# A change to a kernel

A Trainium2 kernel in Tile. Each change is traced through the code before it is run; then its result is given, and at the end why.

## The inputs

From the reference program:

~~~python
D_MODEL = 1024
BATCH = 1
SEQ = 1024
DEPTH = 2
GRID_W = 64
ROPE_THETA = 10000.0
Q_BLOCK = 128
RMS_EPS = 1e-6
LN_EPS = 1e-5
HEAD_DIM = 64
GQA_Q_HEADS = 8
GQA_KV_HEADS = 2
GQA_GROUP = GQA_Q_HEADS // GQA_KV_HEADS
GQA_WIDTH = GQA_Q_HEADS * HEAD_DIM
HY_WIDTH = 256
HY_EMB = 33
HY_FILTER_HIDDEN = 64
HY_FAST_DECAY = 0.3
HY_SLOW_DECAY = 1.5
HY_TARGET = 1e-2
MLA_HEADS = 4
MLA_Q_RANK = 256
MLA_KV_RANK = 128
MLA_NOPE = 64
MLA_ROPE = 32
MLA_V = 64
MLA_WIDTH = MLA_HEADS * MLA_V
D_MIX = GQA_WIDTH + HY_WIDTH + MLA_WIDTH
IN_SIZES = (GQA_WIDTH, GQA_KV_HEADS * HEAD_DIM, GQA_KV_HEADS * HEAD_DIM,
            3 * HY_WIDTH, MLA_Q_RANK, MLA_KV_RANK, MLA_ROPE)
D_IN = sum(IN_SIZES)
IN_SPLITS = tuple(int(s) for s in np.cumsum(IN_SIZES)[:-1])
N_MEM = 256
MEM_HEADS = 4
MEM_HEAD_DIM = D_MODEL // MEM_HEADS
N_EXPERTS = 16
EC_FACTOR = 2
EXPERT_FF = 512
DN_ALPHA = (2 * DEPTH) ** 0.25
DN_BETA = (8 * DEPTH) ** -0.25
~~~

The reference program's inputs, by name, type and shape:

~~~text
x: float32 [1, 1024, 1024]
mem: float32 [1, 256, 1024]
w_in: float32 [2, 1024, 1952]
gqa_q_norm: float32 [2, 64]
gqa_k_norm: float32 [2, 64]
hy_conv_w: float32 [2, 3, 768]
hy_conv_b: float32 [2, 768]
hy_w1: float32 [2, 33, 64]
hy_b1: float32 [2, 64]
hy_w2: float32 [2, 64, 64]
hy_b2: float32 [2, 64]
hy_w3: float32 [2, 64, 64]
hy_b3: float32 [2, 64]
hy_wout: float32 [2, 64, 512]
hy_freq: float32 [2, 64]
hy_decay: float32 [2, 2, 256]
hy_bias: float32 [2, 256]
mla_q_norm: float32 [2, 256]
mla_w_uq: float32 [2, 256, 384]
mla_kv_norm: float32 [2, 128]
mla_w_ukv: float32 [2, 128, 512]
w_o: float32 [2, 1024, 1024]
ln1_g: float32 [2, 1024]
ln1_b: float32 [2, 1024]
xa_wq: float32 [2, 1024, 1024]
xa_wkv: float32 [2, 1024, 2048]
xa_wo: float32 [2, 1024, 1024]
ln2_g: float32 [2, 1024]
ln2_b: float32 [2, 1024]
moe_router: float32 [2, 1024, 16]
moe_w_gate: float32 [2, 16, 1024, 512]
moe_w_up: float32 [2, 16, 1024, 512]
moe_w_down: float32 [2, 16, 512, 1024]
ln3_g: float32 [2, 1024]
ln3_b: float32 [2, 1024]
~~~

## The kernel

This version passes the check below. Parts that the changes do not touch are left out, as marked.

~~~python
import math
from contextlib import ExitStack
import numpy as np
import concourse.bacc as bacc
import concourse.bass as bass
import concourse.tile as tile
from concourse import mybir
from concourse.bass_utils import run_bass_kernel_spmd
F32 = mybir.dt.float32
F32R = mybir.dt.float32r
BF16 = mybir.dt.bfloat16
U32 = mybir.dt.uint32
AF = mybir.ActivationFunctionType
OP = mybir.AluOpType
AX = mybir.AxisListType
D = 1024
N = 1024
DEPTH = 2
NT = 8
NE = 16
CAP = 128
ALPHA = (2 * DEPTH) ** 0.25
C_COLS = 416
MLA_SCALE = 96 ** -0.5
XA_SCALE = 256 ** -0.5
NA = 41
MANUAL = {mybir.EngineType.PE, mybir.EngineType.Activation, mybir.EngineType.DVE}
SPLIT = lambda e: 3 if e < 8 else 4
TAIL = 88
ML0 = 1
FM = 14
AT0 = 14
HYP = lambda n: n > 2 and n % 3
UC = 1
UG = 3
EM = 8
TK = lambda t: (9, 10, 0, 6)
BG = lambda t, i: t < 7 or i < 9
BGL = (4, 2, 5, 0)
LS = lambda per, t: False
SPP = lambda j: "p" if j == 3 else "v"
BATCH = ((0, 4), (4, 2))
LASTN = 2
TL = lambda t: "v"
LN3 = (6, 4, 4, 3)
DEEP = lambda e: 37
TP = 0
MV1 = 1
PJ = (14, 15, 16, 17, 18)
GB = (88, 93)
MEMX = {94: 2, 95: 3, 96: 3}
WL = (0, 0, 2, 2)
PLC = (14, 2)
RS = 94
QW = 1
QT0 = 1
VS3 = 1
PS = 97
WG = {9: 2, 10: 2}
R4 = 4
ST = lambda nc: nc.scalar
YB = 1
EARLY = {4: 1, 5: 2, 6: 2, 7: 6, 8: 5}
FWD = ((0, 2), (4, 6), (1, 3), (5, 7))
INV = ((0, 4), (2, 6), (1, 7), (5, 3))
def rope_tables(dim):
    row = np.repeat(np.arange(N // 64), 64).astype(np.float32)
    col = np.tile(np.arange(64), N // 64).astype(np.float32)
    r = dim // 2
    inv = (np.float32(10000.0) ** (-(np.arange(r // 2, dtype=np.float32) * np.float32(2.0) / np.float32(r)))).astype(np.float32)
    c, s = [], []
    for pos in (row, col):
        ang = (pos[:, None] * inv[None, :]).astype(np.float32).astype(np.float64)
        c += [np.cos(ang), np.cos(ang)]
        s += [-np.sin(ang), np.sin(ang)]
    return np.concatenate(c, 1).astype(np.float32), np.concatenate(s, 1).astype(np.float32)
def shape_constants():
    out = {"k_ident": np.eye(128, dtype=np.float32)}
    c, s = rope_tables(64)
    out["k_rope64"] = np.stack([c, s], 1)
    c, s = rope_tables(32)
    out["k_rope32"] = np.stack([c, s], 1)
    t = np.linspace(0.0, 1.0, N, dtype=np.float32)
    fb = np.linspace(1e-4, 15.0, 16, dtype=np.float32)
    w = (np.float32(2.0 * math.pi) * np.arange(N, dtype=np.float32) / np.float32(N)).astype(np.float32)
    ang = (fb[None, :] * w[:, None]).astype(np.float32).astype(np.float64)
    feats = np.concatenate([t[:, None], np.cos(ang), -np.sin(ang)], 1).astype(np.float32)
    perm = np.concatenate([np.arange(r, N, 8) for r in range(8)])
    out["k_feats"] = np.ascontiguousarray(feats[perm].T)
    out["k_tneg"] = np.ascontiguousarray(-t[perm].reshape(8, 128).T)
    i = np.arange(128)
    out["k_tri"] = np.stack([(i[:, None] <= i[None, :]), np.ones((128, 128), bool)]).astype(np.float32)
# ... lines 93 to 96 left out
    for r in range(8):
        th = np.pi * np.outer(8 * m + r, 2 * m + 1) / 2048
        cs.append(np.stack([np.cos(th), np.sin(th)]))
# ... lines 100 to 106 left out
class Weight:
# ... lines 108 to 111 left out
    def get(self):
        if self.parts is None:
            h = self.net.big(self.shape, F32R, name=self.name + "h")
            lo = self.net.big(self.shape, F32R, name=self.name + "l")
            self.net.split(h, lo, self.raw, self.le)
            self.parts = h, lo
        return self.parts
class Net:
    def __init__(self, ctx, tc, A, taps=None):
        self.tc, self.nc, self.A, self.taps = tc, tc.nc, A, taps
        self.cp = ctx.enter_context(tc.tile_pool(name="cp", bufs=1))
# ... lines 123 to 126 left out
        self.dp = ctx.enter_context(tc.tile_pool(name="dp", bufs=1, space=bass.MemoryType.DRAM))
        self.flip = 0
    def big(self, shape=(128, 1024), dt=F32, name="a"):
        return self.ap.tile(list(shape), dt, tag="A", name=name)
# ... lines 131 to 136 left out
    def psT(self, shape=(128, 512)):
        return self.ps.tile(list(shape), F32, tag="T", name="T", bufs=2)
    def psO(self, shape=(128, 512)):
        return self.ps.tile(list(shape), F32, tag="O", name="O", bufs=2)
# ... lines 141 to 161 left out
    def consts(self):
        nc, cp, A = self.nc, self.cp, self.A
# ... lines 164 to 176 left out
        self.ud = self.dp.tile([7, 128, 1024], F32, name="ud")
        self.fd = [self.dp.tile([4, 128, 1024], F32, name=f"fd{l}") for l in range(DEPTH)]
    def tables(self):
        nc, cp, A = self.nc, self.cp, self.A
# ... lines 181 to 198 left out
    def to_T(self, T, pair, xs):
        H, L = T
        hf, p = divmod(pair, 2)
        for jp in range(4):
            if p == 0:
                H[hf][jp] = self.big((128, 2, 512), F32R, name="xh")
                L[hf][jp] = self.big((128, 2, 512), F32R, name="xl")
            pt = self.psT((128, 2, 2, 128))
            for j2 in range(2):
                for i in range(2):
                    j = 2 * jp + j2
                    self.nc.tensor.transpose(pt[:, j2, i, :], xs[i][:, j * 128:(j + 1) * 128], self.ident)
            d = slice(p * 256, p * 256 + 256)
            self.split(H[hf][jp][:, :, d], L[hf][jp][:, :, d], pt.rearrange("p a b c -> p a (b c)"))
            yield
    @staticmethod
    def tok(T, t, k):
        return T[t // 4][k // 2][:, k % 2, (t % 4) * 128:(t % 4) * 128 + 128]
    @staticmethod
    def half(T, hf, k):
        return T[hf][k // 2][:, k % 2, :]
    def rms_rope(self, P, nt, nh, cs, up="p"):
# ... lines 221 to 226 left out
        nc.vector.reduce_sum(ss, sq.rearrange("p t h d -> p (t h) d"), axis=AX.X)
# ... lines 228 to 248 left out
    def rope_gain(self, l):
        nc, A = self.nc, self.A
# ... lines 251 to 253 left out
        for nm, key in (("rq", "gqa_q_norm"), ("rk", "gqa_k_norm")):
# ... lines 255 to 257 left out
            gs.append(g)
# ... lines 259 to 261 left out
        for g in gs:
# ... lines 263 to 268 left out
            res.append(t)
        yield res
    def in_proj(self, l, T, fill=iter(())):
        nc, A = self.nc, self.A
        XH, XL = T
        W = A["w_in"][l]
# ... lines 275 to 278 left out
        def go(ws, P, t, ks=range(8)):
            per = 8 // len(ws)
            for k in ks:
                h, lo = ws[k // per].get()
# ... lines 283 to 286 left out
        cw = self.cp.tile([128, 6, 4], F32, name="cw", tag="cw")
# ... lines 288 to 297 left out
        for w in wl:
            w.get()
            yield
        for t in range(NT):
            if t in (4, 6):
                load_u(t // 2 - 2)
            if t == NT - 1:
                wus[0].get()
            P = self.psO()
            for k in range(0, 8, 2):
                go(wl, P[:, :416], t, (k, k + 1))
                next(fill, None)
# ... lines 310 to 314 left out
            for i, (a, n) in enumerate(((0, 256), (256, 128))):
# ... lines 316 to 318 left out
            for i, (a, n, g) in enumerate(((0, 256, gq), (256, 128, gk))):
# ... lines 320 to 325 left out
        late = []
# ... lines 327 to 337 left out
        for n, c in enumerate(order):
# ... lines 339 to 344 left out
            if n == 5:
                for w in wkv:
                    w.get()
            wh, wl = wus.pop(n).get()
            P = self.psS()
            for k in range(8):
                if k % 2 == 0:
                    next(latent, None)
                if k == UC and late:
                    conv(*late.pop())
                if k == UG and n < 5:
                    wus[n + 1].get()
# ... lines 357 to 362 left out
            late.append((c, P))
            yield
        conv(*late.pop())
        drain(latent)
# ... lines 367 to 395 left out
        def q_turn(t, st):
# ... lines 397 to 403 left out
            self.QS.append(q)
        held = {}
        for n in range(NT + 5):
            parts = iter(())
            m = n - 3
            if m >= 0:
                parts = (kv_turn if m < 2 else q_turn)(m if m < 2 else m - 2, held.pop(m))
            if n < 2:
# ... lines 412 to 414 left out
                for w in wq[2 * n:2 * n + 2]:
                    w.get()
            elif n < NT + 2:
# ... lines 418 to 422 left out
            drain(parts)
            m = n - 2
            if 0 <= m < NT + 2:
                held[m] = (kv_split if m < 2 else q_split)(m if m < 2 else m - 2, held[m])
            if n < NT + 2:
# ... lines 428 to 439 left out
            eng.tensor_tensor(y5[:, :, :, b, :], x5[:, :, :, 1 - b, :],
                                    s5[:, :, :, b, :].to_broadcast([128, nh, 2, 8]), OP.mult)
        eng.tensor_tensor(dst, t1, t2, OP.add)
    def mix_dst(self, f, *halves):
        j, r = divmod(f, 128)
        for hf in halves:
            if self.mix[hf][j // 2] is None:
                self.mix[hf][j // 2] = self.big((128, 2, 512), name="mix")
        return r, j
    def scores(self, passes):
        S = self.psS()
        for n, (a, b) in enumerate(passes):
            for hf in range(2):
                self.nc.tensor.matmul(S[:, hf * 512:hf * 512 + 512], a, b[hf],
                                      start=n == 0, stop=n == len(passes) - 1)
        nm = self.sml(1, "nm")
        self.nc.vector.tensor_reduce(nm, S, axis=AX.X, op=OP.max, negate=True)
        return S, nm
    def exps(self, S, nm, den):
        E = self.big(name="E")
        self.nc.scalar.activation(E, S, AF.Exp, bias=nm, scale=1.0, accum_out=den)
        return E
    def turn(self, P, PH, PL, i):
        for g in range(2):
            pt = self.psT((128, 4, 128))
            for k in range(4):
                kt = g * 4 + k
                self.nc.tensor.transpose(pt[:, k, :], P[:, kt * 128:(kt + 1) * 128], self.ident)
            d = slice(i * 128, i * 128 + 128)
            self.split(PH[g][:, :, d], PL[g][:, :, d], pt)
    def values(self, O, PH, PL, rd, V, half):
        nc = self.nc
        for k in range(4):
            kt = half * 4 + k
            v = V(kt)
            nc.tensor.matmul(O[:, :256], v, PH[half][:, k, :], start=kt == 0, stop=False)
            nc.tensor.matmul(O[:, :256], v, PL[half][:, k, :], start=False, stop=kt == 7)
        if half:
            for i in range(2):
                nc.tensor.transpose(O[0:64, 256 + i * 128:384 + i * 128], rd[:, i:i + 1].to_broadcast([128, 64]), self.ident)
    def put(self, O, tp, f):
        nc = self.nc
        r, j = self.mix_dst(f, tp // 2)
        hf, p = divmod(tp, 2)
        s = slice(r, r + 64)
        lo = self.tp.tile([128, 3, 256], F32, tag="olo", name="olo", bufs=2)
        nc.scalar.activation(lo[s, 0], O[64:128, 0:256], AF.Copy)
        nc.scalar.activation(lo[s, 1], O[0:64, 0:256], AF.Copy)
        nc.scalar.activation(lo[s, 2], O[0:64, 256:512], AF.Copy)
        nc.gpsimd.tensor_tensor(lo[s, 0], lo[s, 0], lo[s, 1], OP.add)
        nc.gpsimd.tensor_tensor(self.mix[hf][j // 2][s, j % 2, p * 256:p * 256 + 256], lo[s, 0], lo[s, 2], OP.mult)
    def attention(self, n_pairs, pair, side, lead=3):
        its = [(n, i) for n in range(n_pairs) for i in range(2)]
        E, PT, den, O, late, out = {}, {}, {}, {}, [], []
        for n in range(len(its) + lead + 3):
            for q in out:
                tp, _, _, f = pair(q)
                self.put(O.pop(q), tp, f)
            out = []
            if late and late[0][1]:
                q = late[0][0]
                rd = self.sml(2, "rd")
                self.nc.vector.reciprocal(rd, den[q])
                den[q] = rd
            sc = None
            if n < len(its):
                p, i = its[n]
                tp, passes = pair(p)[:2]
                sc = self.scores(passes(tp * 2 + i))
            side(n, 0)
            m = n - lead
            if 0 <= m < len(its):
                p, i = its[m]
                if i == 0:
                    PT[p] = ([self.big((128, 4, 256), F32R, name="PH") for _ in range(2)],
                             [self.big((128, 4, 256), F32R, name="PL") for _ in range(2)])
                self.turn(E.pop(m), *PT[p], i)
            side(n, 1)
            if sc:
                p, i = its[n]
                if i == 0:
                    den[p] = self.sp.tile([128, 2], F32, tag="den", name="den", bufs=6)
                E[n] = self.exps(*sc, den[p][:, i:i + 1])
            if late:
                q, half = late.pop(0)
                if half == 0:
                    O[q] = self.psO()
                self.values(O[q], *PT[q], den[q], pair(q)[2], half)
                if half:
                    out.append(q)
                    del PT[q], den[q]
            if 0 <= m < len(its) and its[m][1]:
                late += [(its[m][0], 0), (its[m][0], 1)]
            side(n, 2)
            yield
    def gqa(self):
        def pair(tp, h):
            kv = h // 4
            def late():
                k = [[x[:, f * 512:f * 512 + 512] for f in range(2)] for x in self.KS[kv]]
                return (tp, lambda t: [(self.QS[t][:, h, :], k[0]), (self.QS[t][:, h, :], k[1])],
                        lambda kt: self.VS[kt // 4][:, kt % 4, kv, :], h * 64)
            return late
        return [pair(tp, h) for tp in range(4) for h in range(8)]
    def latents(self, l):
        nc, A = self.nc, self.A
        wq = Weight(self, A["mla_w_uq"][l].rearrange("(k p) n -> p k n", p=128), (128, 2, 384), "uq", "p")
        wk = Weight(self, A["mla_w_ukv"][l], (128, 512), "ukv", "p")
        made = {}
        def tiles(key, n, shape, name):
            if key not in made:
                made[key] = [self.big(shape, F32R, name=name) for _ in range(n)]
            return made[key]
        def spill(key, i, np=128):
            for j, x in enumerate(made.pop(key)):
                nc.sync.dma_start(self.ld[l][i + j][0:np], x.rearrange("p a b -> p (a b)" if len(x.shape) == 3 else "p a b c -> p (a b c)")[0:np].bitcast(F32))
        def unit(t):
            c = self.tp.tile([128, 416], F32, tag="m", name="c", bufs=3)
            nc.sync.dma_start(c, self.cd[l][t * 128:(t + 1) * 128, :])
            yield
# ... lines 560 to 568 left out
            (qh, ql), (kh, kl) = wq.get(), wk.get()
# ... lines 570 to 599 left out
        while n < NT or active:
# ... lines 601 to 603 left out
            if n < NT and len(active) < 3:
                active.append(unit(n))
# ... lines 606 to 660 left out
    def filter_mlp(self):
        nc, A = self.nc, self.A
# ... lines 663 to 665 left out
        for i, k in enumerate(("hy_freq", "hy_b1", "hy_b2", "hy_b3")):
# ... lines 667 to 675 left out
        for i in range(3):
# ... lines 677 to 682 left out
            yield from self.sin_reduced(h, P, par[:, 0:1], par[:, i + 1:i + 2])
# ... lines 684 to 703 left out
    def filter_spectra(self):
        nc, A = self.nc, self.A
        ws, decs = [], []
        for l in range(DEPTH):
# ... lines 708 to 713 left out
            ws.append(w)
            decs.append(dec)
# ... lines 716 to 724 left out
        for w in ws:
            hl = self.big((128, 2, 512), F32R, name="woh")
            self.split(hl[:, 0], hl[:, 1], w)
            wp.append(hl)
        order = [(r, l) for st in FWD for r in st for l in range(DEPTH)]
        es, ends = {}, []
        def decay(j):
            if j < len(order):
                r, l = order[j]
                es[j] = self.tmp(name="win")
                nc.scalar.activation(es[j], decs[l], AF.Exp, scale=tneg[:, r:r + 1])
        def window(j):
            r, l = order[j]
            a = slice(l * 64, l * 64 + 64)
            P, c = self.psO(), slice(r * 128, r * 128 + 128)
            nc.tensor.matmul(P, self.f3[l][:, c], wp[l][:, 0], start=True, stop=False)
            nc.tensor.matmul(P, self.f3[l][a, c], wp[l][a, 1], start=False, stop=True)
            e = es.pop(j)
            nc.vector.tensor_tensor(e, e, P, OP.mult)
            if r == 0:
                nc.vector.memset(e[0:1, 256:512], 0.0)
                nc.vector.tensor_tensor(e[0:1, 0:256], e[0:1, 0:256], bias[0:1, l, :], OP.add)
            pm = self.tmp(name="pm")
            nc.gpsimd.tensor_tensor(pm[:, 0:256], e[:, 0:256], e[:, 256:512], OP.add)
            nc.gpsimd.tensor_tensor(pm[:, 256:512], e[:, 0:256], e[:, 256:512], OP.subtract)
            hl = self.big((128, 2, 512), F32R, name="pmh")
            ends.append((hl[:, 0], hl[:, 1], pm))
            return hl
        def parts(n):
            while len(ends) > n:
                self.split(*ends.pop(0))
        def dft(r, l, i, tab, hl, U, V):
            P = self.psS((128, 4, 256))
            both = r % 4 > 0
            for cs in range(2):
                d = slice(0, 512) if both else slice(cs * 256, cs * 256 + 256)
                o = P[:, cs * 2:cs * 2 + 2, :].rearrange("p a c -> p (a c)")[:, d]
                self.mm3(o, tab[:, 0, i, cs, :], tab[:, 1, i, cs, :], hl[:, 0, d], hl[:, 1, d], True, True)
            nc.scalar.activation(U, P[:, 0::3, :], AF.Copy)
            if both:
                nc.vector.tensor_copy(V, P[:, 1:3, :])
        decay(0)
        yield
        sh = (128, 2, 2, 256)
        U, V = [[], []], [[], []]
        old = []
        for n in range(9):
            new = []
            for l in range(DEPTH):
                if n < 8:
                    new.append(window(2 * n + l))
                    parts(1)
                    decay(2 * n + l + 1)
                    yield
                elif l == 0:
                    parts(0)
                if n > 0:
                    r, i = order[2 * n - 2][0], (n - 1) % 2
                    if i == 0:
                        U[l].append(self.big(sh, name="X"))
                    if r in (2, 1, 5):
                        V[l].append(self.big(sh, name="X"))
                    dft(r, l, i, tab, old[l], U[l][-1][:, i], V[l][-1][:, int(r in (6, 3, 7))] if r % 4 else None)
                    yield
            old = new
            if n % 2 == 0 and n < 8:
                tab = nxt.pop()
                if n < 6:
                    nxt.append(self.table("k_dft", n // 2 + 1))
        for i, x in enumerate(U[1] + V[1]):
            nc.sync.dma_start(self.ud[i], x.rearrange("p a b c -> p (a b c)"))
        uv = dict(enumerate(U[0] + V[0]))
        del U, V, x
        for _ in self.filter_radix(0, uv.pop, nc.vector):
            yield
            yield
    def filter_later(self):
        def load(i):
            x = self.big((128, 2, 2, 256), name="X")
            self.nc.sync.dma_start(x, self.ud[i].rearrange("p (a b c) -> p a b c", a=2, b=2))
            return x
        xs = {i: load(i) for i in (2, 3)}
        def get(i):
            order = (2, 3, 5, 6, 0, 1, 4)
            for j in order[:min(7, order.index(i) + 3)]:
                if j not in xs:
                    xs[j] = load(j)
            x, xs[i] = xs[i], None
            return x
        yield from self.filter_radix(1, get, self.nc.vector)
    def filter_radix(self, l, get, eng):
        tt, sh = eng.tensor_tensor, (128, 2, 2, 256)
        def two(i, j):
            a, b = get(i), get(j)
            o = self.big(sh, name="bf")
            tt(o, a, b, OP.add)
            yield
            tt(a, a, b, OP.subtract)
            yield
            return o, a
        O, Od = yield from two(2, 3)
        Oe, Dd = yield from two(5, 6)
        Q = self.big(sh, name="bf")
        tt(Q[:, 0], Od[:, 0], Od[:, 1], OP.subtract)
        tt(Q[:, 1], Dd[:, 0], Dd[:, 1], OP.add)
        del Od, Dd
        yield
        u, w = get(0), get(1)
        E, D = self.big(sh, name="bf"), self.big(sh, name="bf")
        tt(E, u, w, OP.add)
        yield
        tt(D[:, 0], u[:, 0], w[:, 0], OP.subtract)
        del u, w
        w = get(4)
        tt(D[:, 1], w[:, 0], w[:, 1], OP.subtract)
        del w
        yield
        def store(i, f):
            self.nc.sync.dma_start(self.fd[l][i], f.rearrange("p a b c -> p (a b c)"))
        yield from self.radix(store, E, O, Oe, (0, 1), D, Q, tt)
    def radix(self, emit, E, O, Oe, b2, D, Q, tt):
        sh = (128, 2, 2, 256)
        self.nc.scalar.activation(Q, Q, AF.Copy, scale=math.sqrt(0.5))
        S, AB = (self.big(sh, name="bf") for _ in range(2))
        tt(S[:, 0], E[:, 0], E[:, 1], OP.add)
        tt(S[:, 1], O[:, 0], O[:, 1], OP.add)
        yield
        tt(AB[:, 0], E[:, 0], E[:, 1], OP.subtract)
        tt(AB[:, 1], Oe[:, b2[0]], Oe[:, b2[1]], OP.subtract)
        yield
        tt(E, D, Q, OP.add)
        yield
        tt(O, D, Q, OP.subtract)
        yield
        f = self.big(sh, name="Z")
        tt(f[:, 0], S[:, 0], S[:, 1], OP.add)
# ... lines 861 to 863 left out
        for n, x in enumerate((AB, E, O)):
            f = self.big(sh, name="Z")
            for i, op in enumerate((OP.add, OP.subtract)):
# ... lines 867 to 869 left out
    def hyena(self, l):
        nc, A = self.nc, self.A
        sh = (128, 2, 2, 256)
        X = []
# ... lines 874 to 881 left out
        for n in range(5):
            if n < 4:
                tab = nxt.pop()
                if n < 3:
                    nxt.append(self.table("k_dft", n + 1))
                pt = self.psT((128, 2, 2, 128))
                for i, r in enumerate(FWD[n]):
# ... lines 889 to 892 left out
                ready.append((tab, zt))
                yield
            if n > 0:
                tab, zt = ready.pop(0)
# ... lines 897 to 900 left out
                x = self.big(sh, name="X")
                self.evac(x, P)
                X.append(x)
                yield
        del zv
        tt = nc.gpsimd.tensor_tensor
        E, O, D, Od, Q = (self.big(sh, name="bf") for _ in range(5))
        for o, a, b, op in ((E, X[0], X[1], OP.add), (O, X[2], X[3], OP.add),
                            (D, X[0], X[1], OP.subtract), (Od, X[2], X[3], OP.subtract)):
# ... lines 910 to 913 left out
        del X[:]
        yield
        Z = {}
        yield from self.radix(Z.__setitem__, E, O, O, (0, 1), D, Q, tt)
        del E, O, D, Od, Q
        Y = []
        for i in range(4):
# ... lines 921 to 925 left out
            z, z2 = Z.pop(i), t1[:, d, 1]
# ... lines 927 to 934 left out
            Y.append(y)
            yield
        del Z
        E, O, D, Od, Q = (self.big(sh, name="bf") for _ in range(5))
# ... lines 939 to 948 left out
        del Y
        yield
        G = {}
        yield from self.radix(G.__setitem__, E, O, O, (1, 0), D, Q, tt)
        del E, O, D, Od, Q
# ... lines 954 to 957 left out
        ready, late = [], []
        for n in range(6):
            if n < 4:
                ah = self.big(sh, F32R, name="abh")
                al = self.big(sh, F32R, name="abl")
                self.split(ah, al, G.pop(n), "p")
                tab = nxt.pop()
                if n < 3:
                    nxt.append(self.table("k_idft", n + 1))
                ready.append((n, ah, al, tab))
                yield
            if late:
                q, t = late.pop()
# ... lines 971 to 984 left out
            if 0 < n < 5:
                q, ah, al, tab = ready.pop(0)
# ... lines 987 to 993 left out
                late.append((q, t))
# ... lines 995 to 1016 left out
    def out_weights(self, W, ks):
        return [Weight(self, W[k * 128:(k + 1) * 128, :], (128, 1024), "wo", "p" if k % 2 else "v") for k in ks]
    def split_pair(self, raw, p):
        hf, c = p // 2, slice((p % 2) * 256, (p % 2) * 256 + 256)
        H = [self.big((128, 4, 256), F32R, name="mh") for _ in range(2)]
# ... lines 1022 to 1026 left out
    def proj_ln(self, raw, ws, res, g, b, emit, turned, per=2, bg=iter(())):
        nc = self.nc
        ws[0].get()
        HL = {0: self.split_pair(raw, 0)}
        ws[1].get()
# ... lines 1032 to 1039 left out
        done, tg = [], iter(())
        for t in range(NT + 2):
            if per == 2:
                tg = turned((t - 3) // 2) if t % 2 and t >= 3 else iter(())
            if t < NT:
                if t + 1 < NT:
                    load(t + 1)
                P = [self.psS((128, 512)) for _ in range(2)]
                H, L = HL[t // 2]
                d = slice((t % 2) * 128, (t % 2) * 128 + 128)
                r, st = rs.pop(t), None
# ... lines 1051 to 1054 left out
                for i in range(16):
                    n, k = divmod(i, 8) if t else (i % 2, i // 2)
                    if t == 0 and k < 6:
                        ws[k + 2].get()
                    wh, wl = ws[k].get()
                    h, lo = H[k // 4][:, k % 4, d], L[k // 4][:, k % 4, d]
                    self.mm3(P[n], h, lo, wh[:, n * 512:n * 512 + 512], wl[:, n * 512:n * 512 + 512], k == 0, k == 7)
                    if i == EM and done:
                        emit(*done.pop())
                    if per == 1 and i == TK(t)[0]:
                        tg = turned(t - 1) if t else tg
                    if per == 1 and i in TK(t) or per == 2 and i % 4 == 3 and t + 1 < NT:
# ... lines 1067 to 1071 left out
            if per == 2 or t >= NT:
                drain(tg)
            if t % 2 == 0 and t + 2 < NT:
                HL[t // 2 + 1] = self.split_pair(raw, t // 2 + 1)
            if done:
                emit(*done.pop())
            if per == 1 and t == NT:
# ... lines 1079 to 1083 left out
                drain(tg)
            if t < NT:
# ... lines 1086 to 1088 left out
                done.append((t, r))
            yield
    def mem_load(self):
        ms = []
        for mt in range(2):
            ms.append(self.big(name="mem"))
            self.nc.sync.dma_start(ms[mt], self.A["mem"][mt * 128:(mt + 1) * 128, :])
# ... lines 1096 to 1110 left out
    def mem_k(self, l):
# ... lines 1112 to 1117 left out
        ws[0].get()
        yield
        ws[1].get()
        yield
        for h in range(4):
            kk = self.big((128, 2, 2, 256), F32R, name="kk")
            for d in range(2):
                wh, wl = ws.pop(0).get()
                if h * 2 + d < 5:
                    ws.append(load(h * 2 + d + 3))
                P = self.psS((128, 256)) if l else self.psO((128, 256))
                for k in range(8):
                    self.mm3(P, wh[:, k, :], wl[:, k, :], MH[k // 4][:, k % 4, :], ML[k // 4][:, k % 4, :], k == 0, k == 7)
                    if k == 3:
                        yield
                        if len(ws) > 1:
                            ws[1].get()
# ... lines 1135 to 1137 left out
    def mem_v(self, l):
# ... lines 1139 to 1144 left out
        for w in nxt[:4 if l else 2]:
            w.get()
            yield
        MH, ML = self.MH, self.ML
        later = []
        if l:
            later = [load(1, k) for k in range(0, 8, 2)]
            yield
        for n in range(2):
            ws, nxt = nxt, later
            vv = [self.big((128, 2, 2, 256), F32R, name="vv") for _ in range(2)]
            for mt in range(2):
                P = self.psS((128, 512)) if l else self.psO()
                d = slice(mt * 128, mt * 128 + 128)
                for k in range(8):
                    wh, wl = ws[k // 2].get()
                    if k % 2 and mt == 0 and k < 5:
                        ws[k // 2 + 2].get()
                    if k in (3, 7) and n == 0 and (l or mt):
                        nxt[k // 4 + 2 * mt * (l > 0)].get()
                    self.mm3(P, MH[k // 4][:, k % 4, d], ML[k // 4][:, k % 4, d], wh[:, k % 2, :], wl[:, k % 2, :], k == 0, k == 7)
                    if n == 0 and k % 4 == 3 and not l:
                        nxt.append(load(1, len(nxt) * 2))
# ... lines 1168 to 1174 left out
    def cross(self, l, T):
        nc, A = self.nc, self.A
        XH, XL = T
# ... lines 1178 to 1186 left out
        ws[0].get()
        yield
        def query(h, d, hf):
# ... lines 1190 to 1202 left out
            if hf == 1 and n < 7 or QW and n == hf == 0:
                ws[n + 1].get()
            wh, wl = ws[n].get()
# ... lines 1206 to 1209 left out
        def score(h, hf):
# ... lines 1211 to 1217 left out
            nc.vector.tensor_reduce(nm, S, axis=AX.X, op=OP.max, negate=True)
            nc.vector.tensor_scalar(nm, nm, XA_SCALE, None, op0=OP.mult)
            E = self.big((128, 4, 256), name="xE")
# ... lines 1221 to 1227 left out
        def turn(h, hf):
            PT = st[h][4]
            E = PT[hf]
# ... lines 1231 to 1238 left out
        def value(h, hf, ds=(0, 1)):
# ... lines 1240 to 1242 left out
            for d in ds:
                O = self.psO()
# ... lines 1245 to 1296 left out
        raw = self.cp.tile([128, 8, 16], F32, name="rt", tag="rt")
# ... lines 1298 to 1301 left out
    def router(self, w, X, t):
        nc = self.nc
        P = self.psO((128, 128))
        for k in range(8):
            for a in range(2):
                nc.tensor.matmul(P[0:32], w[:, k, :], X[a][:, k, :], start=k + a == 0, stop=k + a == 8)
# ... lines 1308 to 1313 left out
        nc.vector.tensor_reduce(s, P.rearrange("p a e -> p e a"), axis=AX.X, op=OP.add)
        e = self.aff[:, t, 0:16]
        nm = self.sml(1, "rnm")
        nc.vector.tensor_reduce(nm, s, axis=AX.X, op=OP.max, negate=True)
# ... lines 1318 to 1322 left out
    def combine(self, x, z, Y, X, rows, n, m):
# ... lines 1324 to 1327 left out
        for h, op in enumerate(ops):
            tt(y[:, :, h], x, z[:, :, ::-1], op)
        yield
        while s:
            a, b = (T[rows, 0:w].rearrange("p (g h s) -> p g h s", h=2, s=s) for T in (Y, X))
            for h, op in enumerate((OP.max, OP.min)):
                tt(b[:, :, h], a[:, :, 0], a[:, :, 1], op)
            X, Y, s = Y, X, s // 2
            yield
        return Y, X
    def rank(self, t0, n, top=None):
        nc = self.nc
        W = self.tmp((128, 4, CAP), name="rk")
        Y, X, C = W[:, 0], W[:, 1], W[:, 2]
# ... lines 1342 to 1344 left out
        for r in range(4):
            ms = [(Y[:, i:i + 32], X[:, i + r * 8:i + r * 8 + 8]) for i in range(0, n * 32, 32)]
# ... lines 1347 to 1353 left out
        while n > 1:
            n //= 2
            x = X[:, 0:2 * n * m].rearrange("p (n h m) -> p n h m", h=2, m=m)
            X, Y = yield from self.combine(x[:, :, 0], x[:, :, 1], Y, X, slice(0, 128), n, m)
            m *= 2
        for rows, d in ((96, 32), (32, 64)):
            for o in range(0, rows, 64):
                nc.vector.tensor_copy(C[o:o + 32, 0:m], X[o + d:o + d + 32, 0:m])
            r = slice(0, rows)
            X, Y = yield from self.combine(X[r, 0:m].unsqueeze(1), C[r, 0:m].unsqueeze(1), Y, X, r, 1, m)
            m = min(2 * m, CAP)
        if top is not None:
            r = slice(0, 32)
            X, Y = yield from self.combine(X[r].unsqueeze(1), top[r].unsqueeze(1), Y, X, r, 1, CAP)
        return X
    def route(self, bg):
        nc, cp = self.nc, self.cp
# ... lines 1371 to 1380 left out
        W = self.tmp((128, CAP), name="rW")
        a = yield from self.rank(NT - LASTN, LASTN)
        drain(bg)
        nc.vector.tensor_tensor(W[r], a[r], self.top[r, ::-1], OP.max)
        th = self.sml(1, "rth")
        nc.vector.tensor_reduce(th[r], W[r], axis=AX.X, op=OP.min)
# ... lines 1387 to 1391 left out
        for j, op in enumerate((OP.is_gt, OP.is_equal)):
            nc.vector.tensor_tensor(M[:, j], aff, tb.unsqueeze(1).to_broadcast([128, 8, 16]), op)
        C = self.psT((128, 2, 8, 16))
        mm, tri, one = nc.tensor.matmul, self.tri[:, 0, :], self.tri[:, 1, :]
        mm(C, tri, M, start=True, stop=False)
        for t in range(NT):
            for j in range(2):
                if t < NT - 1:
                    mm(C[:, j, t + 1:], one, M[:, j, t:t + 1].to_broadcast([128, NT - 1 - t, 16]), start=False, stop=False)
            mm(C[:, 1], one, M[:, 0, t:t + 1].to_broadcast([128, NT, 16]), start=False, stop=t == NT - 1)
# ... lines 1402 to 1415 left out
    def pick(self, e, oh):
        nc = self.nc
        P = self.psT((128, 8))
        for t in range(NT):
            nc.tensor.matmul(P[:, 0:5], oh[:, :, t], self.payload[:, t, e, :], start=t == 0, stop=t == NT - 1)
# ... lines 1421 to 1434 left out
    def expert_weights(self, l):
        for kind, e, u in self.expert_units():
            r = slice(u * 256, u * 256 + 256)
            for i in range(2):
# ... lines 1439 to 1444 left out
                self.ew.append(w)
                yield
        self.more = False
    def experts(self, l, loads):
        nc = self.nc
        X, IG, H, P, O, HT = {}, {}, {}, {}, {}, {}
        def gather(e, oh):
            IG[e] = self.pick(e, oh)
            X[e] = self.big(name="xg")
            nc.gpsimd.indirect_dma_start(out=X[e], out_offset=None, in_=self.x2d[l][:, :],
# ... lines 1455 to 1462 left out
        def turn(e):
            xg = X[e]
            X[e] = [self.big((128, 8, 128), F32R, name="xt") for _ in range(2)]
            drain(self.turn_tile(xg, *X[e], "p" if e and TP else "v"))
        def take(e):
            w = self.ew.pop(0)
            w.get()
            for x in self.ew[:SPLIT(e)]:
                x.get()
            while len(self.ew) + sum(x.parts is not None for x in self.ew) + 2 < DEEP(e) and next(loads, None) is None and self.more:
                pass
            return w.get()
        def gu(e, u):
            if u == 0:
                P[e] = self.psS()
            xh, xl = X[e]
# ... lines 1479 to 1483 left out
            if u == 3:
                H[e] = self.tmp(name="hid")
                nc.scalar.activation(H[e], P[e][:, 0:512], AF.Silu)
                nc.vector.tensor_tensor(H[e], H[e], P.pop(e)[:, 512:1024], OP.mult)
                del X[e]
        def hidden(e):
# ... lines 1490 to 1494 left out
            del H[e]
        def down(e, u):
# ... lines 1497 to 1504 left out
            if u == 1 and l == DEPTH - 1 and e == NE - 1:
                gt = IG.pop(e)[1]
                ye = self.big(name="ye")
                self.ye = [self.big((128, 1024), F32R, name="yp") for _ in range(2)]
                for n in range(2):
                    c = slice(n * 512, n * 512 + 512)
                    nc.scalar.activation(ye[:, c], O[e][n], AF.Copy, scale=gt)
                    self.split(self.ye[0][:, c], self.ye[1][:, c], ye[:, c])
            elif u == 1:
                ye = self.big(name="ye") if e == NE - 1 else self.tp.tile([128, 1024], F32, tag="ye", name="ye", bufs=1)
                ix, gt = IG.pop(e)
                for n in range(2):
                    nc.scalar.activation(ye[:, n * 512:n * 512 + 512], O[e][n], AF.Copy, scale=gt)
                nc.gpsimd.indirect_dma_start(out=self.yd[l][:, :], out_offset=bass.IndirectOffsetOnAxis(ap=ix, axis=0),
                                             in_=ye, in_offset=None, compute_op=OP.add)
                del O[e], HT[e]
        ib = self.tp.tile([128, 128], BF16, tag="olo", name="ib", bufs=2)
        nc.gpsimd.tensor_copy(ib, self.ident)
        ohs = [self.chosen(e) for e in range(2)]
        gather(0, ohs[0])
        gather(1, ohs[1])
        for w in self.ew[:SPLIT(0)]:
            w.get()
        turn(0)
        yield
        for kind, e, u in self.expert_units():
            if kind == "gu":
                if l == DEPTH - 1 and (e, u) == PLC:
                    places(oh)
                gu(e, u)
                if u == 0 and e:
                    hidden(e - 1)
                if u == 0 and e + 2 < NE:
                    oh = self.chosen(e + 2)
                if u == 2 and e + 1 < NE:
                    turn(e + 1)
                if u == 1 and e + 2 < NE:
                    gather(e + 2, oh)
            else:
                if u == 0 and e == NE - 1:
                    hidden(e)
                down(e, u)
            yield
    def run(self):
        nc, A = self.nc, self.A
        self.consts()
        ms = self.mem_load()
        mlp = self.filter_mlp()
        next(mlp)
        T = self.new_T()
        memv, memk = self.mem_v(0), self.mem_k(0)
        next(memv)
        for n, _ in enumerate(self.mem_turned(ms)):
            if n >= 2:
                next(memv)
        for n, _ in enumerate(memv):
            if n >= ML0:
                next(mlp, None)
            if n in (9, 13, 15):
                next(memk)
        self.tables()
        fill = self.filter_spectra()
        xs = [self.big(name="x") for _ in range(NT)]
        for n, _ in enumerate(memk):
            next(mlp, None)
            if n in (8, FM):
                next(fill)
        drain(mlp)
        proj = self.in_proj(0, T, fill)
        turns = chain(*(self.to_T(T, p, xs[2 * p:2 * p + 2]) for p in range(4)))
        n = 0
        for n in range(20):
            next(fill)
            if n < 12:
                next(fill)
            if n < NT:
                nc.sync.dma_start(xs[n], A["x"][n * 128:(n + 1) * 128, :])
            if n >= 4:
                next(turns, None)
            if n in PJ:
                next(proj)
        drain(turns)
        for l in range(DEPTH):
            res = A["x"] if l == 0 else self.x3d
            self.mix = [[None] * 4, [None] * 4]
            wo = []
            gqa, (mla, back) = self.gqa(), self.mla(l)
            hy = self.hyena(l)
            later = self.filter_later() if l == 0 else iter(())
            def side(n, at):
                if at != 2:
                    return
                if HYP(n):
                    next(hy, None)
                if 57 <= n < 64 or n in (70, 78, 86):
                    next(back, None)
                if n in (84, 86, 88, 90, 92, 94, 96, 97):
                    wo.extend(self.out_weights(A["w_o"][l], [len(wo)]))
            ATS = 0
            att = self.attention(48, lambda n: gqa[n]() if n < 32 else mla[n - 32], side)
            for n, _ in enumerate(proj, NT if l else 0):
                if n == NT - 1 + (l > 0):
                    drain(mem if l else fill)
                if n == 18:
                    next(hy)
                if AT0 + NT + 2 <= n:
                    next(att)
                    next(att)
                    ATS += 2
            st1 = {}
            def emit1(t, x):
                nc.sync.dma_start(self.x1d[l][t * 128:(t + 1) * 128, :], x)
                self.tap(f"x1_{l}_{t}", x)
                st1[t] = x
            def turned1(p):
                yield from self.to_T(T1, p, [st1.pop(2 * p), st1.pop(2 * p + 1)])
            pl = self.proj_ln(self.mix, wo, res, A["ln1_g"][l], A["ln1_b"][l], emit1, turned1)
            for n, _ in enumerate(att, ATS):
                if n == PS:
                    next(pl)
            if PS > 101:
                next(pl)
            T1 = self.new_T()
            cross = self.cross(l, T1)
            for n, _ in enumerate(pl):
                if n in (NT - 3, NT - 2, NT - 1, NT):
                    next(cross)
            wo2 = []
            rw = self.router_weights(l)
            T2 = self.new_T()
            st2 = {}
            def emit2(t, x):
                self.tap(f"x2_{l}_{t}", x)
                y = self.big(name="y0")
                nc.scalar.activation(y, x, AF.Copy, scale=ALPHA)
                ST(nc).dma_start(self.x2d[l][t * 128:(t + 1) * 128, :], x)
                ST(nc).dma_start(self.yd[l][t * 128:(t + 1) * 128, :], y)
                st2[t] = x
            def turned2(t):
                X = [self.big((128, 8, 128), F32R, name="xt") for _ in range(2)]
                yield from self.turn_tile(st2.pop(t), *X, TL(t))
                yield from self.router(rw, X, t)
                self.ranked += 1
                yield
            def first():
                top = None
                for t, n in BATCH:
                    while self.ranked < t + n:
                        yield
                    top = yield from self.rank(t, n, top)
                self.top = top
            self.ranked, bg = 0, first()
            pl = self.proj_ln(self.xo, wo2, self.x1d[l], A["ln2_g"][l], A["ln2_b"][l], emit2, turned2, 1, bg)
            for n, _ in enumerate(cross):
                if n in (6, 7, 8, 9):
                    wo2 += self.out_weights(A["xa_wo"][l], [2 * (n - 6), 2 * (n - 6) + 1])
                for _ in range(WG.get(n, 0)):
                    next(w for w in wo2 if w.parts is None).get()
                if n == 11:
                    next(pl)
                if n >= 3:
                    next(later, None)
                    next(later, None)
            self.more = True
            self.ew, loads = [], self.expert_weights(l)
            for n, _ in enumerate(pl):
                for _ in range(2 * EARLY.get(n, 0)):
                    next(loads)
            drain(beside(self.route(bg), bg))
            ahead = l + 1 < DEPTH
            def load(ts):
                rs = []
                for t in ts:
                    rs.append(self.big(name="r3"))
                    nc.sync.dma_start(rs[-1], self.yd[l][t * 128:(t + 1) * 128, :])
                return rs
            for n, _ in enumerate(self.experts(l, loads)):
                if n == TAIL and ahead:
                    ms = self.mem_load()
                    T = self.new_T()
                    memv = self.mem_v(1)
                    memk = self.mem_k(1)
                    mem = chain(self.mem_turned(ms), memv, memk)
                    turns = iter(())
                    proj = self.in_proj(l + 1, T, both(lambda: turns, mem))
                    next(memv)
                if n == GB[ahead]:
                    g = self.bcast(A["ln3_g"][l], 1024, "lng")
                    b = self.bcast(A["ln3_b"][l], 1024, "lnb")
                if ahead:
                    for _ in range(MEMX.get(n, 0)):
                        next(mem)
                if n == RS and not ahead:
                    rs = load(range(NT))
            if ahead:
                for _ in range(MV1):
                    next(mem)
                rs = load(range(4))
                next(proj)
                if R4 == 0:
                    rs += load(range(4, NT))
                next(memk)
            for t in range(NT + (4 if ahead else 0)):
                if ahead:
                    if t >= 3 and t % 2 and t <= NT + 1:
                        p = t // 2 - 1
                        turns = self.to_T(T, p, rs[2 * p:2 * p + 2])
                    if t >= 4:
                        next(proj)
                    else:
                        if R4 == 1:
                            rs += load([4 + t])
                        if R4 == 2 and t in (1, 2):
                            rs += load([2 + 2 * t, 3 + 2 * t])
                        if R4 == 3 and t in (0, 1):
                            rs += load([4 + 2 * t, 5 + 2 * t])
                        for i in range(LN3[t]):
                            next(turns, None)
                            next(mem, None)
                        for i in range(WL[t]):
                            next(proj)
                if t < NT:
# ... lines 1727 to 1738 left out
                    self.layer_norm(rs[t], g, b, not ahead and t < NT - 1, None, P)
                    nc.sync.dma_start((A["out"] if l == DEPTH - 1 else self.x3d)[t * 128:(t + 1) * 128, :], rs[t])
def drain(g):
    for _ in g:
        pass
def beside(main, side):
    for _ in main:
# ... lines 1746 to 1752 left out
def chain(*gs):
    for g in gs:
        yield from g
def merge(main, side, per):
    n = 0.0
    for _ in main:
# ... lines 1759 to 1762 left out
    drain(side)
def build(tc, A, taps=None):
# ... lines 1765 to 1768 left out
NAMES = ['x', 'mem', 'w_in', 'gqa_q_norm', 'gqa_k_norm', 'hy_conv_w', 'hy_conv_b', 'hy_w1', 'hy_b1', 'hy_w2',
# ... lines 1770 to 1772 left out
def arrays(inputs):
    a = {n: np.ascontiguousarray(inputs[n]) for n in NAMES}
    a["x"] = a["x"].reshape(N, D)
    a["mem"] = a["mem"].reshape(256, D)
# ... lines 1777 to 1781 left out
    A = {n: nc.dram_tensor(n, v.shape, mybir.dt.from_np(v.dtype), kind="ExternalInput").ap() for n, v in a.items()}
# ... lines 1783 to 1787 left out
~~~

## The check

Each version is built for the chip and then run in the instruction-level simulator with its race detector on. The run must end, and the outputs must be finite and agree with the reference within bounds. A version can fail by a data race, a semaphore race, a deadlock, NaN or inf, wrong values, a read of memory that it has not written, or a refusal by the build. The simulator fills memory that was never written with NaN and refuses most reads of bytes that still belong to an earlier tile. Tile gives a tile its slot at its first write; tiles of one tag take their slots in the order in which the code first writes them, while other ready work may be reordered; a deadlock over slots is found when the kernel is built.

## Change 1, to the kernel above

~~~diff
--- before.py
+++ after.py
@@ -785,19 +785,19 @@
                     if r in (2, 1, 5):
                         V[l].append(self.big(sh, name="X"))
                     dft(r, l, i, tab, old[l], U[l][-1][:, i], V[l][-1][:, int(r in (6, 3, 7))] if r % 4 else None)
+                    for X, at, done in ((U, 0, i), (V, 4, r in (6, 3, 7))):
+                        if l and done:
+                            nc.sync.dma_start(self.ud[at + len(X[1]) - 1], X[1][-1].rearrange("p a b c -> p (a b c)"))
+                            X[1][-1] = None
                     yield
             old = new
             if n % 2 == 0 and n < 8:
                 tab = nxt.pop()
                 if n < 6:
                     nxt.append(self.table("k_dft", n // 2 + 1))
-        for i, x in enumerate(U[1] + V[1]):
-            nc.sync.dma_start(self.ud[i], x.rearrange("p a b c -> p (a b c)"))
         uv = dict(enumerate(U[0] + V[0]))
-        del U, V, x
-        for _ in self.filter_radix(0, uv.pop, nc.vector):
-            yield
-            yield
+        del U, V
+        yield from self.filter_radix(0, uv.pop, nc.vector)
     def filter_later(self):
         def load(i):
             x = self.big((128, 2, 2, 256), name="X")
@@ -1564,26 +1564,37 @@
                 next(memk)
         self.tables()
         fill = self.filter_spectra()
-        xs = [self.big(name="x") for _ in range(NT)]
+        xs = []
+        turns = iter(())
+        def filling():
+            for n, _ in enumerate(fill, 1):
+                if n % 4 == 0:
+                    next(turns, None)
+                if n > 32 or n % 2 == 0:
+                    yield
+        filled = filling()
+        proj = self.in_proj(0, T, filled)
+        def load_x(n):
+            xs.append(self.big(name="x"))
+            nc.sync.dma_start(xs[n], A["x"][n * 128:(n + 1) * 128, :])
         for n, _ in enumerate(memk):
             next(mlp, None)
+            if n < 4:
+                load_x(n)
             if n in (8, FM):
                 next(fill)
+            if n in (9, 11, 12, 13, 14):
+                next(proj)
+            if n >= 8:
+                if n == 8:
+                    turns = chain(*(self.to_T(T, p, xs[2 * p:2 * p + 2]) for p in range(2)))
+                next(turns, None)
         drain(mlp)
-        proj = self.in_proj(0, T, fill)
-        turns = chain(*(self.to_T(T, p, xs[2 * p:2 * p + 2]) for p in range(4)))
-        n = 0
-        for n in range(20):
-            next(fill)
-            if n < 12:
-                next(fill)
-            if n < NT:
-                nc.sync.dma_start(xs[n], A["x"][n * 128:(n + 1) * 128, :])
-            if n >= 4:
-                next(turns, None)
-            if n in PJ:
-                next(proj)
         drain(turns)
+        for n in range(4, NT):
+            load_x(n)
+        turns = chain(*(self.to_T(T, p, xs[2 * p:2 * p + 2]) for p in range(2, 4)))
+        del xs
         for l in range(DEPTH):
             res = A["x"] if l == 0 else self.x3d
             self.mix = [[None] * 4, [None] * 4]
@@ -1604,7 +1615,7 @@
             att = self.attention(48, lambda n: gqa[n]() if n < 32 else mla[n - 32], side)
             for n, _ in enumerate(proj, NT if l else 0):
                 if n == NT - 1 + (l > 0):
-                    drain(mem if l else fill)
+                    drain(mem if l else filled)
                 if n == 18:
                     next(hy)
                 if AT0 + NT + 2 <= n:
~~~

### Trace

1. The diff, hunk by hunk.
 - `filter_spectra`: the stores of layer 1's U and V into `self.ud` move from after the DFT loop to just after each completed tile, and each list entry becomes `None`. Tag A, DRAM `ud[0..6]`.
 - Its tail: `del U, V` drops `x`, and `filter_radix` yields once per step instead of twice.
 - `run`, x loads: `xs` is built lazily by `load_x`, with four loads inside the memk loop and four after it. Tag A, input `x`.
 - `run`, pacing: `filling` wraps `fill` and advances `turns`. Five `next(proj)` calls and the turns of pairs 0 and 1 move into the memk loop. PSUM tags T, O and S; tag A.
 - Layer loop: `drain(filled)` replaces `drain(fill)`.

2. Do the early stores hit the same `ud` rows? FWD gives r = 0,2,4,6,1,3,5,7 for n = 1..8, with i = 0,1,0,1,0,1,0,1. U[1] grows at n = 1,3,5,7 and is done at i = 1, so `at + len(X[1]) - 1` is 0,1,2,3 at n = 2,4,6,8. V[1] grows at r = 2,1,5 (n = 2,5,7) and is done at r = 6,3,7 (n = 4,6,8), giving rows 4,5,6. The old `enumerate(U[1] + V[1])` gave those rows.

3. Is a `None` entry used later? After n = 2, U[1][-1] is None, but n = 3 has i = 0 and appends before `U[l][-1][:, i]`. V[1] becomes None at n = 4; n = 5 has r = 1 and appends. For r = 4 the second destination is None by `if r % 4 else None`. At n = 8 the stores follow the last dft. Both halves are written by then: i = 0 then 1 for U; `int(r in (6, 3, 7))` gives 0 then 1 for V. Closed.

4. Names: `X`, `at`, `done` are new and shadow nothing read later. `x` is no longer bound, and `del U, V` no longer names it. `X` still refers to V's list after the loop, so V[0]'s tiles keep a Python reference. Does that hold slots? A release depends on a tile's accessors. The old `xs` likewise kept eight references through all of `run`, whose experts take up to `DEEP(e)` = 37 A slots; with NA = 41 those eight could not also have been occupied if NA is the count. Closed on that basis.

5. `load_x` appends at index n: 0..3 in the memk loop, 4..7 afterwards, so `xs[n]` exists. `chain(*( ... ))` slices eagerly, hence pairs 2 and 3 keep their tiles past `del xs`. Deleting a closure variable is legal, and `load_x` is not called again. `filling` reads `turns` at call time and sees the second chain.

6. Does the memk loop reach n = 14? mem_k shows 2 yields, then one at k = 3 for each of 8 (h, d); lines 1135 to 1137 are left out. If those add one per group the total is at least 18; three are taken at memv n = 9, 13, 15, leaving at least n = 0..14. This fits `FM = 14`. Five proj steps then occur at 9, 11, 12, 13, 14.

7. Are those five steps preparation only? Layer 1 calls proj 1 + WL sum 4 = 5 times before eight calls for t = 0..7, and then enumerates from NT. The old PJ also had five. With wl split so that `per = 8 // len(ws)`, four weights plus one earlier yield fit. Thus t = 0 starts in the layer loop, after `drain(mlp)` and `drain(turns)`. The windows read `self.f3` only from `filled`, so f3 is written first. T's pairs 0 and 1 are complete as well.

8. Are pairs 2 and 3 ready for t = 4? `filled` yields at fill steps 2, 4, ..., 32, so its m-th call reaches step 2m. in_proj makes four calls per t: steps 8, 16, 24, 32 after t = 0, 1, 2, 3. `n % 4 == 0` moves `turns` at steps 4, 8, ..., 32, eight times. Each pair has four yields after their splits. Pair 2 is done at step 16 and pair 3 at step 32, which is the last call of t = 3. `tok` for t = 4 reads half 1 afterwards. Exact fit, closed.

9. Is the spectrum finished before hyena? DFT steps are 2 for n = 0, four for each n = 1..7, two for n = 8: 32. The two direct `next(fill)` calls cover setup yields, as before. The radix has 7 yields before `self.radix`, four visible inside it and a few in left-out lines, one per call over t = 4..7. `n == NT - 1` drains the rest; `next(hy)` comes at n = 18. Closed. filter_later's read of `ud` is ordered by Tile's dependency on the DRAM tile.

10. PSUM: in_proj's `P = self.psO()` now stays open across windows, and O has `bufs=2`. One slot holds P, the other serves windows one at a time: two matmuls, then `tensor_tensor(e, e, P, OP.mult)`. Slots come from the free pool, so successive windows reuse the second. P and the window tile have different banks, so window's `start=True` clears no has_written bit of P; the Trainium skill's PSUM page limits the clearing to the bank written. dft uses S and to_T uses T, both evacuated within the step.

11. Tag A, the critical place. Live tiles in code order at n = 5, l = 1 (steps 21, 22): T 16, wl 8, xs 2, `woh` 2, `pmh` 3, tables 2, layer 0's U and V 5, layer 1's U and V 2. That is 40 against NA = 41, assuming one slot each and that raw weights are freed. At n = 6: 16 + 8 + 2 + 2 + 3 + 2 + 7 = 40. At n = 7, l = 1, windows finished and one table: 16 + 8 + 2 + 3 + 1 + 7 + 2 = 39. The pool's `bufs` line and decay tiles are left out, so the margin is not proved.

12. Would a small excess make a cycle? The layer 1 stores need only written U and V; the turns of pair 3 read loaded x and write existing T tiles. The stores can run ahead. The old order held 14 U and V tiles beside T 16 and most wl tiles at run n = 17, which was heavier (about 43 by the same count), and it built. No cycle found.

13. Radix phase, t = 4..7: T 16, wl 8, radix at most 8 (O, Oe, Q, E, D, u, w and the tile from `get(4)` at its widest), plus the raws of `load_u` at t = 4 and 6 and the two tiles of `wus[0].get()` at t = 7. This leaves room under 41.

14. Does `tmp` block? One `win` and one `pm` now stay pending across in_proj's normalisation at lines 310 to 325. The pending `pm` needs only its split. The `win` needs a later `pm`, so it effectively occupies one slot while in_proj takes its own. The pool's count and those lines are left out; this is a residual risk, not a finding.

15. Memk phase, among others: first half of T 8, wl 8, x 4, MH and ML 4, and memk's weights and kk. Around 35 for these on the printed shapes, with x freed as pairs turn. No cycle visible.

16. Weighing: indices, data order and PSUM close. The riskiest new access is in_proj's read of half 1 at t = 4, closed by `if n % 4 == 0: next(turns, None)` with eight steps by fill step 32. What remains is a slot deadlock in tag A or `tmp` whose counts are unseen. The forecast is a pass, with deadlock as the alternative.

Verdict before the run: it passes the check (chance of passing: 70 in 100).

### Result

The version deadlocked.

~~~text
DeadlockException: Deadlock detected!
Tile mgq_13926 (needed by I-13927, InstDMACopy from kernel.py::160) is waiting for a slot of tag 'mgq' (without tag= or offset=, a tile's tag is its name) of pool 'cp' (bufs=1); all of that tag's slots are held by mgq_616.
Tile mgk_13928 (needed by I-13929, InstDMACopy from kernel.py::160) is waiting for a slot of tag 'mgk' (without tag= or offset=, a tile's tag is its name) of pool 'cp' (bufs=1); all of that tag's slots are held by mgk_618.
Tile cw_13930 (needed by I-13931, InstDMACopy from kernel.py::289) is waiting for a slot of tag 'cw' (without tag= or offset=, a tile's tag is its name) of pool 'cp' (bufs=1); all of that tag's slots are held by cw_620.
Tile rqg_15076 (needed by I-15077, InstDMACopy from kernel.py::257) is waiting for a slot of tag 'rqg' (without tag= or offset=, a tile's tag is its name) of pool 'cp' (bufs=1); all of that tag's slots are held by rqg_1749.
Tile rkg_15078 (needed by I-15079, InstDMACopy from kernel.py::257) is waiting for a slot of tag 'rkg' (without tag= or offset=, a tile's tag is its name) of pool 'cp' (bufs=1); all of that tag's slots are held by rkg_1751.
Tile rt_21581 (needed by I-21582, InstDMACopy from kernel.py::1298) is waiting for a slot of tag 'rt' (without tag= or offset=, a tile's tag is its name) of pool 'cp' (bufs=1); all of that tag's slots are held by rt_8254.
Tile pmh_1192 (needed by I-1222, InstActivation from kernel.py::145) is waiting for a slot of tag 'A' of pool 'ap' (bufs=41); all of that tag's slots are held by X_1011, X_1161, X_1162, X_1197, X_1198, X_860, X_923, dec_566, dec_571, f3_503, f3_504, tab_1147, tab_997, wih_679, wih_707, wih_732, wih_766, wil_680, wil_708, wil_733, wil_767, woh_758, woh_761, x_803, x_805, xh_1020, xh_1083, xh_579, xh_628, xh_652, xh_683, xh_869, xh_933, xl_1021, xl_1084, xl_580, xl_629, xl_653, xl_684, xl_870, xl_934.
[cut]
~~~

## Trying a fix

`pmh_1192`, split after the next `window`, finds all 41 slots of tag A taken: 16 `xh`/`xl`, 8 `wih`/`wil`, 7 `X`, 2 each of `x`, `woh`, `tab`, `dec` and `f3`. Step 11 left out the last four. In code order two `pmh` come on top, so 43 are asked for. The layer 1 dft at n = 6 needs this `pmh`, and only that dft completes two `X` for their store. The message is cut; its `cp` waits likely only follow. `if n % 4 == 0:` set it off: pair 2 takes eight half-1 tiles by fill step 16, although t = 4 first reads them after step 32. A repair must keep them out of the window phase. Spilling layer 0 as well would alter more; postponing these turns suffices.

~~~diff
--- before.py
+++ after.py
@@ -1569,5 +1569,6 @@
         def filling():
             for n, _ in enumerate(fill, 1):
-                if n % 4 == 0:
+                if n >= 29:
+                    next(turns, None)
                     next(turns, None)
                 if n > 32 or n % 2 == 0:
~~~

At n = 5 and 6 tag A now asks for 8 T, 8 weights, 4 x, 6 of `woh`, `dec`, `f3`, 2 tables, 7 X and 2 `pmh`: 37. The last window is step 29, so 6 go before half 1 arrives; later sums reach about 38. Eight turns at steps 29 to 32 still precede t = 4. Risks are setup yields in left-out lines, which could shift the steps, and a hidden fault in another tag. Chance of passing: 74 in 100.

The patched version passed the check.

The run confirms that postponing the half-1 tiles lifts the slot deadlock, and nothing hidden showed; the patched version was not run on a chip. It proves neither the sums of 37 and 38 nor the step numbers, which rest on setup yields in left-out lines. The word "must" in the try is too strong: the run shows only that keeping these tiles out of the window phase suffices, and the eight `wih`/`wil` tiles that the moved `next(proj)` calls bring in early are charged to the same windows. The patch cures the fault for the check. It gives up the spreading of the second `turns` chain, now bunched after the last window; the rest of the change stands.

## Why change 1 failed

Tiles of one tag take their slots in the order in which the code first writes them, so a long-lived set written early is charged to everything written until its last read. Before the change the `range(20)` loop kept both sets away from all but the last few windows: second-half T began only at its n = 12, with 24 or 25 of the 32 fill steps made, and the weight calls at `PJ` began at n = 14.

On a chip. The build stops while the instructions are being ordered, so no program exists and nothing reaches a chip.

The trace in hindsight. Step 11 went wrong. It reached the right tag and phase but left out `f3` and `dec`. `self.f3[l][:, c]` and `nc.scalar.activation(es[j], decs[l], ...)` serve the windows up to the last one, so those tiles needed a pool. The trace remarked only that the decay tiles were left out of the printed code, and it named `f3` only in step 7, for the order of its write and reads. Even the printed 40 left a single slot, which called for asking where the missing tiles live. Its third `pmh` was one too many, since code order needs two at once, but that slack did not cover four missing tiles.

Step 12 then excused any excess by comparing n = 17 of the old loop. There the fill had made two calls for n below 12 and one afterwards, 30 in all, so the windows were done. At the comparable window, near n = 11, the old code had made none of the `PJ` calls and had only half of T. Its claim that the layer 1 stores can run ahead was also wrong where it mattered: the next two of them wait for the n = 6 dft, which needs the very `pmh` that has no slot. Step 8 called the eight turns an exact fit for the read at t = 4 but checked only that they came early enough; the patched version passes with all eight held back to fill steps 29 to 32, which by the count above is after the last window. Step 16 named slot deadlock as the alternative but still forecast a pass.

To carry over. When a change moves a long-lived allocation ahead of another generator's work, list every tile still to be read at the tightest first write, constants included, against the tag's `bufs`. Compare with the passing order at the same point of that work, not at its end.
